# A change to a kernel

A Trainium2 kernel in Tile. Each change is traced through the code before it is run; then its result is given, and at the end why.

## The inputs

From the reference program:

~~~python
D_MODEL = 2048
BATCH = 1
SEQ = 256
DEPTH = 2
DIFF_HEADS = 8
DIFF_HEAD_DIM = 64
DIFF_WIDTH = DIFF_HEADS * 2 * DIFF_HEAD_DIM
PARTIAL_ROPE_DIM = DIFF_HEAD_DIM // 4
MLA_HEADS = 8
MLA_Q_RANK = 512
MLA_KV_RANK = 256
MLA_NOPE_DIM = 128
MLA_ROPE_DIM = 64
MLA_V_DIM = 128
MLA_WIDTH = MLA_HEADS * MLA_V_DIM
IN_SIZES = (DIFF_WIDTH, DIFF_WIDTH, DIFF_WIDTH, MLA_Q_RANK, MLA_KV_RANK, MLA_ROPE_DIM, D_MODEL, D_MODEL)
IN_COLS = 3 * DIFF_WIDTH + MLA_Q_RANK + MLA_KV_RANK + MLA_ROPE_DIM + 2 * D_MODEL
D_FF = -((-8 * D_MODEL) // (3 * 256)) * 256
PLE_DIM = 256
ROPE_THETA = 500000.0
Q_BLOCK = 128
NORM_EPS = 1e-6
SUBLN_EPS = 1e-5
kernel_name = 'hybrid_diffattn_mla_gated_encoder'
_drawn_inputs = setup_inputs
def setup_inputs(seed: int = 0) -> dict:
    key = jax.random.key(seed)
    ks = iter(jax.random.split(key, 32))
    f32 = jnp.float32
    def w(shape, fan_in):
        return jax.random.normal(next(ks), shape, f32) * (fan_in ** -0.5)
    def gain(shape):
        return 1.0 + 0.02 * jax.random.normal(next(ks), shape, f32)
    x = jax.random.normal(next(ks), (BATCH, SEQ, D_MODEL), f32)
    p = jax.random.normal(next(ks), (DEPTH, BATCH, SEQ, PLE_DIM), f32)
    offsets = jax.random.randint(next(ks), (BATCH, 1), 0, SEQ, dtype=jnp.int32)
    positions = jnp.arange(SEQ, dtype=jnp.int32)[None, :] + offsets
    return {
        'x': x,
        'p': p,
        'positions': positions,
        'g_mix': gain((DEPTH, D_MODEL)),
        'w_in': w((DEPTH, D_MODEL, IN_COLS), D_MODEL),
        'lambda_q1': 0.1 * jax.random.normal(next(ks), (DEPTH, DIFF_HEAD_DIM), f32),
        'lambda_k1': 0.1 * jax.random.normal(next(ks), (DEPTH, DIFF_HEAD_DIM), f32),
        'lambda_q2': 0.1 * jax.random.normal(next(ks), (DEPTH, DIFF_HEAD_DIM), f32),
        'lambda_k2': 0.1 * jax.random.normal(next(ks), (DEPTH, DIFF_HEAD_DIM), f32),
        'g_subln': gain((DEPTH, 2 * DIFF_HEAD_DIM)),
        'g_q_latent': gain((DEPTH, MLA_Q_RANK)),
        'w_q_up': w((DEPTH, MLA_Q_RANK, MLA_HEADS * (MLA_NOPE_DIM + MLA_ROPE_DIM)), MLA_Q_RANK),
        'g_kv_latent': gain((DEPTH, MLA_KV_RANK)),
        'w_kv_up': w((DEPTH, MLA_KV_RANK, MLA_HEADS * (MLA_NOPE_DIM + MLA_V_DIM)), MLA_KV_RANK),
        'w_branch_diff': w((DEPTH, DIFF_WIDTH, D_MODEL), DIFF_WIDTH),
        'w_branch_mla': w((DEPTH, MLA_WIDTH, D_MODEL), MLA_WIDTH),
        'w_out': w((DEPTH, D_MODEL, D_MODEL), D_MODEL),
        'g_ffn': gain((DEPTH, D_MODEL)),
        'w_gate_up': w((DEPTH, D_MODEL, 2 * D_FF), D_MODEL),
        'w_down': w((DEPTH, D_FF, D_MODEL), D_FF),
        'w_ple_in': w((DEPTH, PLE_DIM, D_MODEL), PLE_DIM),
        'g_ple': gain((DEPTH, D_MODEL)),
        'w_ple_gate': w((DEPTH, D_MODEL, D_MODEL), D_MODEL),
        'g_final': gain((D_MODEL,)),
    }
def setup_inputs(seed=0):
    import zlib
    import numpy as np
    out = dict(_drawn_inputs(seed))
    spreads = {}
    factors = {'g_mix': 3.196,
     'g_subln': 5.048,
     'g_q_latent': 8.0,
     'g_kv_latent': 8.0,
     'g_ffn': 3.364,
     'g_ple': 153.422,
     'g_final': 23.891}
    for name, (base, spread) in spreads.items():
        noise = np.random.default_rng([zlib.crc32(name.encode()), seed]).standard_normal(out[name].shape)
        drawn = base * np.exp(spread * noise) if base else spread * noise
        out[name] = jnp.asarray(drawn.astype(out[name].dtype))
    for name, factor in factors.items():
        out[name] = (out[name] * factor).astype(out[name].dtype)
    return out
~~~

## The kernel

This version passes the check below.

~~~python
import itertools
import math
from contextlib import ExitStack
import numpy as np
import concourse.bass as bass
import concourse.tile as tile
from concourse import mybir
from concourse._compat import with_exitstack
from concourse.masks import make_identity
F32 = mybir.dt.float32
F32R = mybir.dt.float32r
I32 = mybir.dt.int32
AF = mybir.ActivationFunctionType
ALU = mybir.AluOpType
AX = mybir.AxisListType
P = 128
T = 256
DM = 2048
NC = DM // P
DEPTH = 2
DH = 8
MH = 8
QR = 512
KVR = 256
DFF = 5632
NF = DFF // P
PLE = 256
THETA = 500000.0
EPS = 1e-6
SUB_EPS = 1e-5
MLA_SCALE = (128 + 64) ** -0.5
FF_PARTS = ((0, 14), (14, 28), (28, 44))
PT = 8
W_BUFS = 4
WARM = 8
BOTH = 6
PAD = 96 - 64 - 8
STEP = 48
FIRST = 7
NO_SYNC = mybir.DependencyInfo(mybir.DependencyClass.NoSync, mybir.DependencyReason.DATA)
TWO_PI = 2.0 * math.pi
C1 = 6.28125
C2 = float(np.float32(math.floor((TWO_PI - C1) * 2.0**20) / 2.0**20))
C3 = float(np.float32(TWO_PI - C1 - C2))
ROUND = 12582912.0
PI_IN = float(np.nextafter(np.float32(math.pi), np.float32(0)))
@with_exitstack
def encoder(ctx, tc, x, p, positions, cols, lams, wq, wk, wv, wcq, wckv, wkr, wga, wgb,
            w_q_up, w_kn, w_v, w_bd, w_bm, w_out, w_gate, w_up, w_down, w_pin, w_pg, rope_c, out):
    nc = tc.nc
    V, A, PE = nc.vector, nc.scalar, nc.tensor
    PSUM = bass.MemoryType.PSUM
    pool = lambda name, bufs=1, **k: ctx.enter_context(tc.tile_pool(name=name, bufs=bufs, **k))
    const = pool("const")
    wts = pool("wts")
    tmp = pool("tmp")
    stat = pool("stat")
    ps_mm = pool("ps_mm", 4, space=PSUM)
    ps_s = pool("ps_s", 2, space=PSUM)
    ps_at = pool("ps_at", 2, space=PSUM)
    def scratch(tag, bufs, n=T):
        return tmp.tile([P, n], F32, tag=tag, name=tag, bufs=bufs)
    def bank(ps=ps_at, tag="at", name="at", shape=(P, 2 * T)):
        return ps.tile(list(shape), F32, tag=tag, name=name)
    def tt(o, a, b, op):
        return V.tensor_tensor(out=o, in0=a, in1=b, op=op)
    def stt(o, a, s, b, op0, op1):
        return V.scalar_tensor_tensor(out=o, in0=a, scalar=s, in1=b, op0=op0, op1=op1)
    def ts(o, a, s1, s2, op0, op1=ALU.bypass):
        return V.tensor_scalar(out=o, in0=a, scalar1=s1, scalar2=s2, op0=op0, op1=op1)
    ua = [const.tile([P, 2 * T], F32R, name=f"ua{j}") for j in range(NC)]
    ub = [const.tile([P, 2 * T], F32R, name=f"ub{j}") for j in range(NC)]
    def slot(name):
        return lambda j, dt=F32: const.tile([P, 2, T], dt, tag=f"{name}{j}", name=f"{name}{j}")
    fa, fb, fc = slot("fa"), slot("fb"), slot("fc")
    def operand(t):
        return t.rearrange("p c t -> p (c t)")
    xT = const.tile([P, NC, T], F32, name="xT")
    gcol = const.tile([P, cols.shape[1] + PAD], F32, name="gcol")[:, : cols.shape[1]]
    rc = const.tile([P, rope_c.shape[1]], F32, name="rc")
    nc.scalar.dma_start(gcol, cols)
    off = {}
    at = 0
    for name, n in COLS:
        off[name] = at
        at += n
    def g(name, i=0):
        return gcol[:, off[name] + i : off[name] + i + 1]
    ident = const.tile([P, P], F32, name="ident")
    make_identity(nc, ident)
    ones_r = const.tile([P, P], F32R, name="ones")
    ones = ones_r.bitcast(F32)
    V.memset(ones, 1.0)
    times = const.tile([P, 6], F32, name="times")
    for k in range(6):
        nc.gpsimd.memset(times[:, k : k + 1], 64.0 * 0.25 ** (k % 3) * (EPS if k > 2 else 1.0 / DM))
    halves = rc[:, 4 : 4 + P]
    aside = [fa(j) for j in range(5)]
    posi = aside[0][:, 0, :].bitcast(I32)
    posf = aside[0][:, 1, :]
    def tables():
        V.tensor_copy(posf, posi)
        got = []
        for i, name in enumerate("pm"):
            ang, k, r, a = (aside[j + i][:, m, :] for j in (1, 3) for m in range(2))
            ts(ang, posf, rc[:, 2 * i : 2 * i + 1], None, ALU.mult)
            ts(k, ang, 1.0 / TWO_PI, ROUND, ALU.mult, ALU.add)
            ts(k, k, ROUND, None, ALU.subtract)
            stt(r, k, -C1, ang, ALU.mult, ALU.add)
            stt(r, k, -C2, r, ALU.mult, ALU.add)
            stt(r, k, -C3, r, ALU.mult, ALU.add)
            ts(r, r, PI_IN, -PI_IN, ALU.min, ALU.max)
            stt(a, r, -1.0, r, ALU.mult, ALU.min)
            ts(a, a, math.pi / 2, None, ALU.add)
            cs = const.tile([P, T], F32, name="cos_" + name)
            sn = const.tile([P, T], F32, name="sin_" + name)
            A.activation(cs, a, AF.Sin)
            A.activation(sn, r, AF.Sin)
            ts(sn, sn, rc[:, 2 * i + 1 : 2 * i + 2], None, ALU.mult)
            got += [cs, sn]
        return got
    neg_lam = const.tile([P, DEPTH], F32, name="neg_lam")
    gsub = const.tile([P, DEPTH], F32, name="gsub")
    lam_s = const.tile([P, DEPTH, 2], F32, name="lam_s")
    lam_in = tmp.tile([P, 2, T], F32, tag="E", name="lam_in", bufs=2).rearrange("p l (f d) -> p l f d", f=4)
    def small_loads():
        for o, i in (
            (rc, rope_c),
            (posi, positions.to_broadcast([P, T])),
            (lam_in, lams.to_broadcast([P, DEPTH * 256]).rearrange("p (l f d) -> p l f d", l=DEPTH, f=4)),
        ):
            tc.keep_in_program_order(nc.sync.dma_start(o, i))
    def lambdas():
        prs = fb(2)
        for i in range(DEPTH):
            lam_init = 0.8 - 0.6 * math.exp(-0.3 * i)
            pr = prs[:, i, :128].rearrange("p (f d) -> p f d", f=2)
            tt(pr, lam_in[:, i, 0:2, :], lam_in[:, i, 2:4, :], ALU.mult)
            V.tensor_reduce(out=lam_s[:, i, :], in_=pr, axis=AX.X, op=ALU.add)
            A.activation(lam_s[:, i, :], lam_s[:, i, :], AF.Exp)
            tt(neg_lam[:, i : i + 1], lam_s[:, i, 1:2], lam_s[:, i, 0:1], ALU.subtract)
            ts(neg_lam[:, i : i + 1], neg_lam[:, i : i + 1], -lam_init, None, ALU.add)
            ts(gsub[:, i : i + 1], g("g_subln", i), 1.0 - lam_init, None, ALU.mult)
    def piece(src, n, high=0, low=0):
        w = wts.tile([P, PT * P], F32, tag="w32", name="w32", bufs=W_BUFS)
        lo = wts.tile([P, PT * P + 64], F32R, tag="wlo", name="wlo", bufs=3)[:, low : low + PT * P]
        if not step:
            step.append(wts.tile([P, STEP], F32, tag="step", name="step", bufs=1))
            nc.gpsimd.memset(step[0], 0.0)
        hi = wts.tile([P, PT * P + 64], F32R, tag="whi", name="whi", bufs=3)[:, high : high + PT * P]
        m = n * P
        dst = w[:, :m]
        if len(src.shape) == 3:
            dst = dst.rearrange("p (a b) -> p a b", a=src.shape[1])
        nc.sync.dma_start(dst, src)
        last_split[:] = A.activation(hi[:, :m], w[:, :m], AF.Copy), tt(lo[:, :m], w[:, :m], hi[:, :m].bitcast(F32), ALU.subtract)
        if chores:
            with after_splits():
                chores.pop(0)()
        return hi, lo
    def squared(c):
        for j in range(c // 2, c // 2 + 2):
            sq0.append(fb(j))
            A.activation(sq0[j], xT[:, 2 * j : 2 * j + 2, :], AF.Square)
            if j:
                tt(sq0[0], sq0[0], sq0[j], ALU.add)
    last_split, last_mm, chores, sq0, step = [], [], [], [], []
    def after_splits():
        stack = ExitStack()
        for i in last_split:
            stack.enter_context(tc.issue_after(i.ins))
        return stack
    def emit(acc, hi, lo, at, us, first, last, inside=None):
        for j, u in enumerate(us):
            s, start, stop = slice((at + j) * P, (at + j + 1) * P), first and j == 0, last and j == len(us) - 1
            lead = PE.matmul(acc, hi[:, s], u, start=start, stop=False)
            if inside and inside[0] == j:
                with tc.issue_after(lead.ins):
                    inside[1]()
            rest = PE.matmul(acc[:, T:], lo[:, s], u[:, :T], start=False, stop=stop)
            if inside and inside[0] == j:
                tc.keep_in_program_order(rest)
    def product(src, us, inside=None):
        acc = bank(ps_mm, "mm", "mm")
        n = len(us)
        for a in range(0, n, PT):
            m = min(PT, n - a)
            hi, lo = piece(src[:, a * P : (a + m) * P], m)
            emit(acc, hi, lo, 0, us[a : a + m], a == 0, a + m == n, inside and (inside[0] - a, inside[1]))
        return acc
    def pair(src, us):
        n = len(us)
        hi, lo = piece(src.rearrange("n p m -> p n m"), 2 * n)
        for j in range(2):
            acc = bank(ps_mm, "mm", "mm")
            emit(acc, hi, lo, j * n, us, True, True)
            yield acc
    def joined(acc, o=None):
        t = scratch("join", 3)
        A.activation(t, acc[:, T:], AF.Copy)
        o = scratch("a", 4) if o is None else o
        tt(o, acc[:, :T], t, ALU.add)
        return o
    def split(u, src, gain=None):
        hi, lo = u[:, :T], u[:, T:]
        if gain is None:
            return A.activation(hi, src, AF.Copy), tt(lo, src, hi.bitcast(F32), ALU.subtract)
        return A.activation(hi, src, AF.Copy, scale=gain), stt(lo, src, gain, hi.bitcast(F32), ALU.mult, ALU.subtract)
    def rsqrt(src, n, eps, width):
        v, y, a = (stat.tile([P, 2 * DH], F32, tag="r" + s, name="r" + s, bufs=2)[:, :width] for s in "vya")
        ts(v, src, 1.0 / n, eps, ALU.mult, ALU.add)
        ts(y.bitcast(I32), v.bitcast(I32), -0.5, 1597463007.0, ALU.mult, ALU.add)
        for _ in range(3):
            stt(a, y, -0.5, y, ALU.mult, ALU.mult)
            tt(a, a, v, ALU.mult)
            stt(y, a, 1.5, y, ALU.add, ALU.mult)
        return y
    def rsqrt_column(src, y, tag):
        c = stat.tile([P, 3], F32, tag="c" + tag, name="c" + tag, bufs=1)
        h = stat.tile([P, 1], F32, tag="h" + tag, name="h" + tag, bufs=1)
        yield stt(c, times[:, :3], src, times[:, 3:], ALU.mult, ALU.add)
        yield ts(y.bitcast(I32), c[:, 0:1].bitcast(I32), -0.5, 1597463007.0 - 2.0**31, ALU.mult, ALU.add)
        for k in range(3):
            yield stt(h, y, c[:, k : k + 1], y, ALU.mult, ALU.mult)
            yield stt(y, h, -3.0, y, ALU.add, ALU.mult)
    def square_into(acc, src, first):
        if first:
            A.activation(acc, src, AF.Square)
        else:
            sq = scratch("sq", 2)
            A.activation(sq, src, AF.Square)
            tt(acc, acc, sq, ALU.add)
    def in_parts(sums):
        u = stat.tile([P, 2 * T], F32R, tag="sums", name="sums", bufs=1)
        split(u, sums)
        return u
    def row_norm(u):
        s = bank()
        for j in range(2):
            PE.matmul(s[:, :T], ones_r, u[:, j * T : (j + 1) * T], start=j == 0, stop=j == 1)
        v, a = (scratch("sh", 2) for _ in range(2))
        y = stat.tile([P, T], F32, tag="row", name="row", bufs=2)
        ts(v, s[:, :T], 1.0 / DM, EPS, ALU.mult, ALU.add)
        ts(y.bitcast(I32), v.bitcast(I32), -0.5, 1597463007.0, ALU.mult, ALU.add)
        for _ in range(3):
            stt(a, y, -0.5, y, ALU.mult, ALU.mult)
            tt(a, a, v, ALU.mult)
            stt(y, a, 1.5, y, ALU.add, ALU.mult)
        return y
    def column(row):
        t = scratch("sh", 2)
        c = stat.tile([P, 2], F32, tag="rcol", name="rcol", bufs=1)
        for b in range(2):
            tt(t[:, b * P : (b + 1) * P], row[:, b * P : (b + 1) * P], ident, ALU.mult)
        V.tensor_reduce(out=c, in_=t.rearrange("p (b t) -> p b t", b=2), axis=AX.X, op=ALU.add)
        return c
    def norm(sums, n):
        s = bank()
        for j, a in enumerate(sums):
            for b in range(2):
                PE.matmul(s[:, b : b + 1], a[:, b * P : (b + 1) * P], ones[:, 0:1], start=j + b == 0, stop=j + b == len(sums))
        return rsqrt(s[:, 0:2], n, EPS, 2)
    def spread(col, copied=True):
        s = bank()
        for b in range(2):
            PE.matmul(s[:, b * P : (b + 1) * P], col[:, b : b + 1].to_broadcast([P, P]), ident, start=b == 0, stop=b == 1)
        if not copied:
            return s[:, :T]
        row = stat.tile([P, T], F32, tag="row", name="row", bufs=2)
        A.activation(row, s[:, :T], AF.Copy)
        return row
    def normed(sums, *products):
        rows, parts = [], in_parts(sums)
        inside = (13, lambda: rows.append(row_norm(parts))), None, None
        got = [joined(product(w, us, inside=i)) for (w, us), i in zip(products, inside)]
        return rows[0], got
    def squares():
        return stat.tile([P, T], F32, tag="ssq", name="ssq", bufs=2)
    def stream(us, gain):
        acc = squares()
        def add(c):
            split(us[c], xT[:, c, :], g(gain, c))
            square_into(acc, xT[:, c, :], c == 0)
        return acc, add
    def accumulate(n, acc):
        tt(xT[:, n, :], xT[:, n, :], acc[:, :T], ALU.add)
        tt(xT[:, n, :], xT[:, n, :], acc[:, T:], ALU.add)
    krs = [const.tile([P, 2 * T], F32R, name=f"kr{j}") for j in range(2)]
    for t in krs:
        nc.gpsimd.memset(t.bitcast(F32), 0.0)
    def rotated(a, c_, s_, o=None):
        if o is None:
            r = bank()[:, :T]
            PE.matmul(r, halves, a, start=True, stop=True)
        else:
            r = a
        t = scratch("sh", 2)
        V.stream_shuffle(t, r, SWAP16)
        tt(t, t, s_, ALU.mult)
        tt(a, r, c_, ALU.mult)
        tt(a, a, t, ALU.add)
        if o is None:
            for j, t in enumerate(krs):
                split(t[64 * j : 64 * j + 64], a[64 * j : 64 * j + 64])
        else:
            split(o, a)
    def narrow(src, us):
        acc = bank(ps_mm, "mm", "mm")
        w = wts.tile([P, PT * P], F32, tag="w32", name="w32", bufs=W_BUFS)
        nc.sync.dma_start(w, src)
        w = w.rearrange("p (c m) -> p c m", m=64)
        for a in range(0, NC, PT):
            both = wts.tile([P, PT * P + 64], F32R, tag="whi", name="whi", bufs=3)[:, : PT * P]
            hi, lo = (both.rearrange("p (c f m) -> p c f m", f=2, m=64)[:, :, f, :] for f in range(2))
            part = w[:, a : a + PT, :]
            A.activation(hi, part, AF.Copy)
            tt(lo, part, hi.bitcast(F32), ALU.subtract)
            for j in range(PT):
                PE.matmul(acc, both[:, j * P : (j + 1) * P], us[a + j], start=a + j == 0, stop=a + j == NC - 1)
        return acc
    def three(q, k):
        return [(q[:, :T], k[:, T:]), (q[:, T:], k[:, :T]), (q[:, :T], k[:, :T])]
    def scores(*maps):
        Ss = [bank(ps_s, "S", "S", (P, 2, T)) for _ in maps]
        for b in range(2):
            for j in range(len(maps[0])):
                for S, pairs in reversed(list(zip(Ss, maps))):
                    q, k = pairs[j]
                    PE.matmul(S[:, b, :], q[:, b * P : (b + 1) * P], k, start=j == 0, stop=j == len(pairs) - 1)
        return Ss
    def exps(S, E, scale):
        nm, sm, rs = (stat.tile([P, 2], F32, tag=t, name=t, bufs=4) for t in ("nm", "sm", "rsum"))
        V.tensor_reduce(out=nm, in_=S, axis=AX.X, op=ALU.max, negate=True)
        ts(nm, nm, scale, None, ALU.mult)
        for b in range(2):
            last_exp[0] = A.activation(E[:, b, :], S[:, b, :], AF.Exp, bias=nm[:, b : b + 1], scale=scale, accum_out=sm[:, b : b + 1])
        V.reciprocal(out=rs, in_=sm)
        return rs
    def turned(W, parts=False):
        tp = bank(shape=(P, 2, T))
        for kb in range(2):
            for b in range(2):
                PE.transpose(tp[:, kb, b * P : (b + 1) * P], W[:, b, kb * P : (kb + 1) * P], ident)
        wt = [tmp.tile([P, 2, T], F32R if parts else F32, tag="wt", name="wt", bufs=4) for _ in range(1 + parts)]
        A.activation(wt[0], tp, AF.Copy)
        if not parts:
            return wt[0]
        tt(wt[1], tp, wt[0].bitcast(F32), ALU.subtract)
        return wt
    def head(vals, kb, h):
        return vals[:, kb, h // 4, (h % 4) * P : (h % 4 + 1) * P]
    def weights(tag="E", dt=F32):
        return tmp.tile([P, 2, T], dt, tag=tag, name=tag, bufs=2)
    last_exp = [None]
    SWAP16 = [(j + 16) % 32 for j in range(32)]
    ROPE16 = [(j + 8) if j < 8 else (j - 8) if j < 16 else j for j in range(32)]
    def values(src, us, load=None):
        vals = stat.tile([P, 2, 2, 512], F32, tag="vals", name="vals", bufs=1)
        n = len(us)
        order = [(half, a, 2) for half in range(2) for a in range(0, n, 2)]
        if load:
            order = [(half, a, 1) for a in range(BOTH) for half in range(2)] + [(0, a, 1) for a in range(BOTH, n)] + [(1, a, 2) for a in range(BOTH, n, 2)]
        banks = {}
        for half, a, m in order:
            if a == 0:
                banks[half] = [bank(ps_mm, "mm", "mmv") for _ in range(2)]
            if load and not half and (a < BOTH or a % 2 == 0):
                load(a, 1 if a < BOTH else 2)
            hi, lo = piece(src[half][:, a * 512 : (a + m) * 512], 4 * m, 32, 16)
            for j in range(m):
                s = slice(j * 512, (j + 1) * 512)
                for b in range(2):
                    xh = us[a + j][:, b * P : (b + 1) * P]
                    xl = us[a + j][:, T + b * P : T + (b + 1) * P]
                    PE.matmul(banks[half][b], xh, hi[:, s], start=a + j == 0, stop=False)
                    PE.matmul(banks[half][b], xl, hi[:, s], start=False, stop=False)
                    last_mm[:] = [PE.matmul(banks[half][b], xh, lo[:, s], start=False, stop=a + j == n - 1)]
            if half or a + m < n:
                yield
            if a + m == n:
                for b in range(2):
                    A.activation(vals[:, b, half, :], banks[half][b], AF.Copy)
                if not half:
                    yield vals
    A.activation(lam_s[:, 0, :], ones[:, 0:2], AF.Copy)
    warm = bank()
    for _ in range(WARM):
        PE.matmul(warm[:, :P], ones, ones, start=True, stop=True)
    def load(c, m):
        tc.keep_in_program_order(nc.sync.dma_start(xT[:, c : c + m, :], x[:, c : c + m, :]))
        for j in range(c, c + m):
            split(ua[j], xT[:, j, :], g("g_mix0", j))
    for L in range(DEPTH):
        steps = values(wv[L], ua, None if L else load)
        for vd in steps:
            if L == 0 and vd is not None:
                chores.extend(lambda c=c: squared(c) for c in range(0, NC, 4))
                next(steps)
                small_loads()
                for _ in range(3):
                    next(steps)
                with after_splits():
                    tt(sq0[0][:, 0, :], sq0[0][:, 0, :], sq0[0][:, 1, :], ALU.add)
                    parts_ = in_parts(sq0[0][:, 0, :])
                    R = row_norm(parts_)
                    next(steps)
                    rcol = column(R)
                    cos_p, sin_p, cos_m, sin_m = tables()
                    lambdas()
                break
            if L:
                parts_ = in_parts(acc)
                next(steps)
                R = row_norm(parts_)
                next(steps)
                rcol = column(R)
                break
        for v in steps:
            vd = vd if v is None else v
        for b in range(2):
            ts(vd[:, b], vd[:, b], rcol[:, b : b + 1], None, ALU.mult)
        cr, sr, crm, srm = (t[:, j, :] for t in (fc(0), fc(1)) for j in range(2))
        for o, t in ((cr, cos_p), (sr, sin_p), (crm, cos_m), (srm, sin_m)):
            tt(o, t, R, ALU.mult)
        qk = [(ub[h], operand(fa(h, F32R))) for h in range(DH)]
        def queries_keys(h, *inside):
            for which, w in enumerate((wq, wk)):
                a = joined(product(w[L, h], ua, inside=(8, inside[which]) if inside else None))
                sh = scratch("sh", 2)
                V.stream_shuffle(sh, a, ROPE16)
                tt(sh, sh, sr, ALU.mult)
                tt(a, a, cr, ALU.mult)
                tt(a, a, sh, ALU.add)
                split(qk[h][which], a)
        cq, ckv = ub[8:12], ub[12:14]
        qn, kn, qr = [], [], ub[14:]
        def latent(us, w, raws):
            ss = squares()
            for c in range(len(us)):
                tt(raws[c], joined(product(w[L, c], ua)), R, ALU.mult)
                square_into(ss, raws[c], c == 0)
            return ss
        def latent_norm(us, gain, raws, col):
            rl = spread(col)
            for c in range(len(us)):
                stt(raws[c], raws[c], g(f"{gain}{L}", c), rl, ALU.mult, ALU.mult)
                split(us[c], raws[c])
        def keys_up(n):
            for acc in pair(w_kn[L, n : n + 2], ckv):
                kn.append(operand(fb(len(kn), F32R)))
                split(kn[-1], joined(acc))
        def queries_up(n):
            for acc in pair(w_q_up[L, n : n + 2], cq):
                if n < MH:
                    qn.append(operand(fa(len(qn), F32R)))
                    split(qn[-1], joined(acc))
                else:
                    if n > MH:
                        qr.append(operand(fc(len(qr) - 2, F32R)))
                    at = qr[len(qr) - 1] if n > MH else qr[ropes[0]]
                    rotated(joined(acc), cos_m, sin_m, at)
                    ropes[0] += 1
        ropes = [0]
        raws = [t[:, m, :] for t in (fb(5), fb(6), fb(7)) for m in range(2)]
        rq, rkv = raws[:4], raws[4:]
        skv = latent(ckv, wckv, rkv)
        sq = latent(cq, wcq, rq)
        lcols = []
        queries_keys(0, lambda: lcols.append(norm([skv], KVR)), lambda: lcols.append(norm([sq], QR)))
        queries_keys(1, lambda: latent_norm(ckv, "g_kv_latent", rkv, lcols[0]), lambda: latent_norm(cq, "g_q_latent", rq, lcols[1]))
        def beside():
            for h in range(2, DH):
                if h < 6:
                    keys_up(2 * h - 4)
                elif h == 7:
                    rotated(joined(narrow(wkr[L], ua)), crm, srm)
                yield
                queries_keys(h)
                yield
            settle(0)
            for n in (8, 0, 2, 10):
                gate(wga, gate_a, next(todo))
                queries_up(n)
                yield
            settle(4)
            for n in (4, 6):
                gate(wga, gate_a, next(todo))
                queries_up(n)
            gate(wga, gate_a, next(todo))
        def gate(w, store, n):
            tt(store(n), joined(product(w[L, n], ua)), R, ALU.mult)
        def gate_a(n):
            if n < FIRST:
                return gate_tile(n)
            if n % 2 == 0 or n == FIRST:
                gas.append(fa(n // 2))
            return gas[-1][:, n % 2, :]
        def gate_tile(n):
            if n == len(early):
                early.append(scratch("sq", 2) if n < 2 else scratch("sig", 2) if n < 4 else stat.tile([P, T], F32, tag=f"early{n}", name=f"early{n}", bufs=1))
            return early[n]
        def gate_b(n):
            if n % 2 == 0:
                gbs.append(fb(n // 2))
            return gbs[n // 2][:, n % 2, :]
        gas, gbs, early = [], [], []
        todo = iter(range(2 * NC))
        def fill_gate():
            n = next(todo)
            gate(*((wga, gate_a, n) if n < NC else (wgb, gate_b, n - NC)))
        def sigmoid(sg):
            si = A.activation(sg, sg, AF.Sigmoid)
            tc.add_manual_dep(si.ins, last_exp[0].ins.name, NO_SYNC, reason="one change of tables")
        fill = beside()
        od, ods = [], ub[:8]
        ssd = stat.tile([P, 2 * DH], F32, tag="ssd", name="ssd", bufs=1)
        def diff_weights(h):
            q, k = qk[h]
            E = [weights(), weights("E1")]
            halves = [slice(c * 64, (c + 1) * 64) for c in range(2)]
            r = [exps(S, e, 0.125) for S, e in zip(scores(*(three(q[d], k[d]) for d in halves)), E)]
            ts(r[1], r[1], neg_lam[:, L : L + 1], None, ALU.mult)
            for b in range(2):
                A.activation(E[0][:, b, :], E[0][:, b, :], AF.Copy, scale=r[0][:, b : b + 1])
                stt(E[0][:, b, :], E[1][:, b, :], r[1][:, b : b + 1], E[0][:, b, :], ALU.mult, ALU.add)
            return E[0]
        def diff_out(h, W):
            wt = turned(W)
            yield
            o = bank()
            for b in range(2):
                for kb in range(2):
                    PE.matmul(o[:, b * P : (b + 1) * P], wt[:, kb, b * P : (b + 1) * P], head(vd, kb, h), start=kb == 0, stop=kb == 1)
            f = fa(h)
            od.append(f[:, 0, :])
            A.activation(od[h], o[:, :T], AF.Copy)
            for b in range(2):
                A.activation(f[:, 1, :P], od[h][:, b * P : (b + 1) * P], AF.Square, accum_out=ssd[:, 2 * h + b : 2 * h + b + 1])
        def settle(h0):
            rd = rsqrt(ssd[:, 2 * h0 : 2 * h0 + 8], P, SUB_EPS, 8)
            for h in range(h0, h0 + 4):
                t = bank()
                for b in range(2):
                    o, j = od[h][:, b * P : (b + 1) * P], 2 * (h - h0) + b
                    ts(o, o, rd[:, j : j + 1], None, ALU.mult)
                    PE.transpose(t[:, b * P : (b + 1) * P], o, ident)
                split(ods[h], t[:, :T], gsub[:, L : L + 1])
        def pipelined(weigh, put, heads, step):
            W = weigh(0)
            for h in range(heads):
                step()
                nxt = weigh(h + 1) if h + 1 < heads else None
                out = put(h, W)
                next(out)
                step()
                next(out, None)
                W = nxt
        pipelined(diff_weights, diff_out, DH, lambda: next(fill, None))
        for _ in fill:
            pass
        vm, = (v for v in values(w_v[L], ckv) if v is not None)
        oms = ub[8:]
        def mla_weights(h):
            E = weights()
            S, = scores(three(qn[h], kn[h]) + three(qr[h // 2], krs[h % 2]))
            r = exps(S, E, MLA_SCALE)
            for b in range(2):
                ts(E[:, b, :], E[:, b, :], r[:, b : b + 1], None, ALU.mult)
            return E
        def mla_out(h, W):
            v = head(vm, slice(None), h)
            vs = weights("E1", F32R)
            vh, vl = vs[:, :, :P], vs[:, :, P:]
            A.activation(vh, v, AF.Copy)
            tt(vl, v, vh.bitcast(F32), ALU.subtract)
            wh, wl = turned(W, True)
            yield
            o = bank()
            for kb in range(2):
                for j, (a, b) in enumerate(((vh, wh), (vh, wl), (vl, wh))):
                    PE.matmul(o[:, :T], a[:, kb, :], b[:, kb, :], start=kb + j == 0, stop=kb + j == 3)
            split(oms[h], o[:, :T])
        pipelined(mla_weights, mla_out, MH, fill_gate)
        for n in todo:
            gate(wgb, gate_b, n - NC)
        ms, merged = ua, []
        for n in range(NC):
            ga = early[n] if n < FIRST else gas[n // 2 - FIRST // 2][:, n % 2, :]
            gb = gbs[n // 2][:, n % 2, :]
            with ExitStack() as stack:
                if n > 1:
                    stack.enter_context(tc.issue_after(merged[n - 2].ins))
                sigmoid(ga)
                sigmoid(gb)
            yd = joined(product(w_bd[L, n], ods))
            tt(yd, yd, ga, ALU.mult)
            ym = joined(product(w_bm[L, n], oms))
            tt(ym, ym, gb, ALU.mult)
            tt(yd, yd, ym, ALU.add)
            merged.append(split(ms[n], yd)[0])
        acc, add = stream(ub, f"g_ffn{L}")
        for n in range(NC):
            accumulate(n, product(w_out[L, n], ms))
            add(n)
        R, pre = normed(acc, (w_gate[L, 0], ub), (w_up[L, 0], ub), (w_gate[L, 1], ub))
        pT, es = ua[14:], []
        raw = fb(0)
        nc.scalar.dma_start(raw, p[L])
        for c in range(2):
            split(pT[c], raw[:, c, :])
        for part, (f0, f1) in enumerate(FF_PARTS):
            for f in range(f0, f1):
                a = pre.pop(0) if pre else joined(product(w_gate[L, f], ub))
                tt(a, a, R, ALU.mult)
                s = scratch("sig", 2)
                A.activation(s, a, AF.Sigmoid)
                tt(a, a, s, ALU.mult)
                tt(a, a, R, ALU.mult)
                b = pre.pop(0) if pre else joined(product(w_up[L, f], ub))
                tt(b, b, a, ALU.mult)
                split(ua[f - f0], b)
            last = part == len(FF_PARTS) - 1
            if last:
                acc, add = stream(ub, f"g_ple{L}")
            for n in range(NC):
                accumulate(n, product(w_down[L, n][:, f0 * P : f1 * P], ua[: f1 - f0]))
                if part == 1 and n % 2 == 0:
                    es.append(fa(n // 2))
                    for j, acc_ in enumerate(pair(w_pin[L, n : n + 2], pT)):
                        joined(acc_, es[-1][:, j, :])
                if last:
                    add(n)
        R, pre = normed(acc, *((w_pg[L, n], ub) for n in range(3)))
        final = L == DEPTH - 1
        if final:
            acc = squares()
            def add(n):
                square_into(acc, xT[:, n, :], n == 0)
                A.activation(xT[:, n, :], xT[:, n, :], AF.Copy, scale=g("g_final", n))
        else:
            acc, add = stream(ua, f"g_mix{L + 1}")
        for n in range(NC - 2 * final):
            a = pre.pop(0) if pre else joined(product(w_pg[L, n], ub))
            tt(a, a, R, ALU.mult)
            s = scratch("sig", 2)
            A.activation(s, a, AF.Sigmoid)
            tt(s, s, es[n // 2][:, n % 2, :], ALU.mult)
            tt(xT[:, n, :], xT[:, n, :], s, ALU.add)
            add(n)
    def halves_of(t):
        return t.rearrange("p (h t) -> p h t", h=2)
    ends = (NC - 2, NC - 1)
    whole = {NC - 2: PT, NC - 1: 1}
    parts, banks, tiles_ = {}, {}, {}
    def matmul(*args, **kw):
        return tc.keep_in_program_order(PE.matmul(*args, **kw))
    for n in ends:
        parts[n] = [piece(w_pg[L, n][:, a * P : (a + PT) * P], PT) for a in (0, PT)]
        m = banks[n, 0] = bank(ps_mm, "mm", "mm")
        for j, u in enumerate(ub):
            w, (hi, lo) = slice(j % PT * P, (j % PT + 1) * P), parts[n][j // PT]
            if j < whole[n]:
                matmul(m, hi[:, w], u, start=j == 0, stop=False)
            else:
                matmul(halves_of(m)[:, :, :P], hi[:, w], halves_of(u)[:, :, :P], start=False, stop=False)
            matmul(m[:, T:], lo[:, w], u[:, :T], start=False, stop=j == NC - 1)
    for n in ends:
        m = banks[n, 1] = bank(ps_mm, "mm", "mm")
        for j in range(whole[n], NC):
            w = slice(j % PT * P, (j % PT + 1) * P)
            matmul(halves_of(m[:, :T]), parts[n][j // PT][0][:, w], halves_of(ub[j])[:, :, P:], start=j == whole[n], stop=j == NC - 1)
        tiles_[n] = [scratch(tag, bufs) for tag, bufs in (("join", 3), ("a", 4), ("sig", 2))]
    gains = []
    sqs = [scratch("sq", 2) for _ in range(2)]
    cols_ = [stat.tile([P, 1], F32, tag=f"fin{b}", name=f"fin{b}", bufs=1) for b in range(2)]
    def features(n, b):
        t = slice(b * P, (b + 1) * P)
        m, (rest, *buffers) = banks[n, 0], tiles_[n]
        a, s = (x[:, t] for x in buffers)
        first = n == NC - 2
        if b == 0:
            A.activation(rest if first else rest[:, :P], m[:, T:] if first else m[:, T : 3 * P], AF.Copy)
            if first:
                yield tt(rest, m[:, :T], rest, ALU.add)
                yield tt(a, rest[:, :P], R[:, t], ALU.mult)
            else:
                yield tt(a, m[:, :P], rest[:, :P], ALU.add)
                yield tt(a, a, R[:, t], ALU.mult)
        else:
            if not first:
                yield tt(rest[:, P:], m[:, P:T], rest[:, P:], ALU.add)
            m = banks[n, 1]
            yield tt(a, m[:, P:T], rest[:, P:], ALU.add)
            yield tt(a, m[:, :P], a, ALU.add)
            yield tt(a, a, R[:, t], ALU.mult)
        sigmoid_ = A.activation(s, a, AF.Sigmoid)
        if b == 0 and not first:
            with tc.issue_after(sigmoid_.ins):
                A.activation(rest[:, P:], m[:, 3 * P :], AF.Copy)
        yield tt(s, s, es[n // 2][:, n % 2, t], ALU.mult)
        x_ = xT[:, n, t]
        i = tt(x_, x_, s, ALU.add)
        A.activation(sqs[b][:, n % 2 * P : (n % 2 + 1) * P], x_, AF.Square)
        gains.append(A.activation(x_, x_, AF.Copy, scale=g("g_final", n)))
        yield i
    def transposed(b, q, into, c0=0, c1=4):
        for c in range(c0, c1):
            tc.keep_in_program_order(PE.transpose(into[:, c * P : (c + 1) * P], xT[:, 4 * q + c, b * P : (b + 1) * P], ident))
        return into
    def factors(b):
        s = bank()
        for j, a in enumerate((acc[:, b * P : (b + 1) * P], sqs[b][:, :P], sqs[b][:, P:])):
            matmul(s[:, 0:1], a, ones[:, 0:1], start=j == 0, stop=j == 2)
        return rsqrt_column(s[:, 0:1], cols_[b], f"fin{b}")
    def scaled(o, src, col, engine):
        if engine is A:
            A.activation(o, src, AF.Copy, scale=col)
        else:
            ts(o, src, col, None, ALU.mult)
    def store(b, q, srcs, col, engines):
        o = wts.tile([P, PT * P], F32, tag="w32", name="w32", bufs=W_BUFS)[:, : len(srcs) * 2 * T]
        for k, (src, engine) in enumerate(zip(srcs, engines)):
            scaled(o[:, k * 2 * T : (k + 1) * 2 * T], src, col, engine)
        tc.keep_in_program_order(nc.sync.dma_start(out[b, :, q * 2 * T : (q + len(srcs)) * 2 * T], o))
    def S_bank():
        return operand(bank(ps_s, "S", "S", (P, 2, T)))
    def mm_bank():
        return bank(ps_mm, "mm", "mm")
    def steps(which, n):
        for _ in range(n):
            tc.keep_in_program_order(next(which))
    for _ in features(NC - 2, 0):
        pass
    first, second, third = features(NC - 1, 0), features(NC - 2, 1), features(NC - 1, 1)
    for which, n in ((first, 2), (second, 1), (first, 2), (second, 2), (third, 3)):
        steps(which, n)
    column = factors(0)
    for which, n in ((column, 2), (third, 1), (column, 2), (second, 1), (column, 1), (second, 1), (column, 1), (third, 1), (column, 1), (third, 1), (column, 1)):
        steps(which, n)
    t0 = [transposed(0, q, get()) for q, get in enumerate((S_bank, S_bank, mm_bank, mm_bank))]
    t1 = [transposed(1, q, mm_bank()) for q in range(2)]
    steps(factors(1), 8)
    t1.append(transposed(1, 2, bank()))
    store(0, 0, t0[:1], cols_[0], (A,))
    with tc.issue_after(gains[-1].ins):
        for q, m in ((1, 1), (2, 2)):
            store(0, q, t0[q : q + m], cols_[0], (A, A))
    t1.append(transposed(1, 3, S_bank()))
    for q in (0, 2):
        store(1, q, t1[q : q + 2], cols_[1], (V, A))
COLS = [("g_mix0", 16), ("g_mix1", 16), ("g_ffn0", 16), ("g_ffn1", 16), ("g_ple0", 16), ("g_ple1", 16), ("g_final", 16),
        ("g_q_latent0", 4), ("g_q_latent1", 4), ("g_kv_latent0", 2), ("g_kv_latent1", 2), ("g_subln", 2)]
LATENT_ORDER = [q // 32 * 16 + q % 16 + q % 32 // 16 * 32 for q in range(64)]
def rope_constants():
    c = np.zeros((P, 4 + P), np.float32)
    f32 = np.float32
    for base, dim in ((0, 16), (2, 64)):
        inv = f32(THETA) ** (-np.arange(0, dim, 2, dtype=f32) / f32(dim))
        for q in range(P):
            d = q % 64 if dim < 64 else LATENT_ORDER[q % 64]
            if d < dim:
                c[q, base] = inv[d % (dim // 2)]
                c[q, base + 1] = -1.0 if d < dim // 2 else 1.0
    for q in range(P):
        for m in (q, q ^ 64):
            c[q, 4 + m] = 1.0
    return c
def tiles(w):
    d, k, n = w.shape
    w = w.reshape(d, k // P, P, n // P, P).transpose(0, 3, 2, 1, 4)
    return np.ascontiguousarray(w).reshape(d, n // P, P, k)
def wide(w):
    d, k, n = w.shape
    w = w.reshape(d, k // P, P, n // 512, 512).transpose(0, 3, 2, 1, 4)
    return np.ascontiguousarray(w).reshape(d, n // 512, P, k // P * 512)
def columns(v):
    return v.reshape(-1, P).T
def laid_out(a):
    a = {k: np.asarray(v) for k, v in a.items()}
    w_in = a["w_in"]
    cut = np.cumsum([0, 1024, 1024, 1024, QR, KVR, 64, DM, DM])
    z = [w_in[:, :, cut[j] : cut[j + 1]] for j in range(8)]
    up = a["w_q_up"].reshape(DEPTH, QR, MH, 192)
    kv = a["w_kv_up"].reshape(DEPTH, KVR, MH, 256)
    flat = lambda w: w.reshape(w.shape[0], w.shape[1], -1)
    named = {f"{n}{i}": a[n][i] for n in ("g_mix", "g_ffn", "g_ple", "g_q_latent", "g_kv_latent") for i in range(DEPTH)}
    named["g_final"] = a["g_final"]
    named["g_subln"] = a["g_subln"]
    return {
        "x": np.ascontiguousarray(a["x"][0].T.reshape(NC, P, T).transpose(1, 0, 2)),
        "p": np.ascontiguousarray(a["p"][:, 0].transpose(0, 2, 1).reshape(DEPTH, 2, P, T).transpose(0, 2, 1, 3)),
        "positions": np.ascontiguousarray(a["positions"]),
        "cols": np.ascontiguousarray(np.concatenate([columns(named[n]) for n, _ in COLS], axis=1)),
        "lams": np.ascontiguousarray(np.stack([a["lambda_q1"], a["lambda_q2"], a["lambda_k1"], a["lambda_k2"]], axis=1).reshape(1, -1)),
        "wq": tiles(z[0]), "wk": tiles(z[1]), "wv": wide(z[2]), "wcq": tiles(z[3]), "wckv": tiles(z[4]),
        "wkr": np.ascontiguousarray(z[5][:, :, LATENT_ORDER].reshape(DEPTH, NC, P, 64).transpose(0, 2, 1, 3)).reshape(DEPTH, P, NC * 64), "wga": tiles(z[6]), "wgb": tiles(z[7]),
        "w_q_up": tiles(np.concatenate([flat(up[..., :128]), flat(up[..., 128:][..., LATENT_ORDER])], axis=2)),
        "w_kn": tiles(flat(kv[..., :128])), "w_v": wide(flat(kv[..., 128:])),
        "w_bd": tiles(a["w_branch_diff"]), "w_bm": tiles(a["w_branch_mla"]), "w_out": tiles(a["w_out"]),
        "w_gate": tiles(a["w_gate_up"][:, :, :DFF]), "w_up": tiles(a["w_gate_up"][:, :, DFF:]),
        "w_down": tiles(a["w_down"]), "w_pin": tiles(a["w_ple_in"]), "w_pg": tiles(a["w_ple_gate"]),
        "rope_c": rope_constants(),
    }
def kernel(**inputs):
    import concourse.bacc as bacc
    from concourse.bass_utils import run_bass_kernel_spmd
    nc = bacc.Bacc("TRN2", target_bir_lowering=False, num_devices=1, dynamic_dma_scratch_size=8192)
    arrays, args = {}, []
    for name, a in laid_out(inputs).items():
        arrays[f"in_{name}"] = a
        args.append(nc.dram_tensor(f"in_{name}", a.shape, mybir.dt.from_np(a.dtype), kind="ExternalInput").ap())
    args.append(nc.dram_tensor("out_y", (2, P, DM), F32, kind="ExternalOutput").ap())
    with tile.TileContext(nc, schedule_with_timeline_sim=True) as tc:
        encoder(tc, *args)
    r = run_bass_kernel_spmd(nc, [arrays], core_ids=[0])
    y = r.results[0]["out_y"]
    return np.ascontiguousarray(y).reshape(1, T, DM)
~~~

## The check

Each version is built for the chip and then run in the instruction-level simulator with its race detector on. The run must end, and the outputs must be finite and agree with the reference within bounds. A version can fail by a data race, a semaphore race, a deadlock, NaN or inf, wrong values, a read of memory that it has not written, or a refusal by the build. The simulator fills memory that was never written with NaN and refuses most reads of bytes that still belong to an earlier tile. Tile gives a tile its slot at its first write; tiles of one tag take their slots in the order in which the code first writes them, while other ready work may be reordered; a deadlock over slots is found when the kernel is built. The race detector takes semaphore waits and drains, with what follows from them, as order. Queue order serves between TensorE's matmuls and transposes, except in the row-tile case below; on another engine it does not order a compute instruction's write after an earlier compute instruction's read, whatever the distance. It also counts as data races, when nothing orders them, two engines on one PSUM bank and 32-partition quadrant, reads included; two matmuls from different row tiles of one tiling mode into one bank and quadrant; and two Pool instructions in which different Q7 cores both read or both write the same 16 partitions, the cores being counted from each operand's start partition. A wait on an engine's compute instruction covers its earlier compute instructions. Most reads of SBUF or PSUM bytes last written under another tensor's name are refused, padding included.

## Change 1, to the kernel above

~~~diff
--- before.py
+++ after.py
@@ -331,9 +331,13 @@
     def exps(S, E, scale):
         nm, sm, rs = (stat.tile([P, 2], F32, tag=t, name=t, bufs=4) for t in ("nm", "sm", "rsum"))
         V.tensor_reduce(out=nm, in_=S, axis=AX.X, op=ALU.max, negate=True)
-        ts(nm, nm, scale, None, ALU.mult)
+        if isinstance(scale, float):
+            ts(nm, nm, scale, None, ALU.mult)
+        else:
+            tt(nm, nm, scale, ALU.mult)
         for b in range(2):
-            last_exp[0] = A.activation(E[:, b, :], S[:, b, :], AF.Exp, bias=nm[:, b : b + 1], scale=scale, accum_out=sm[:, b : b + 1])
+            factor = scale if isinstance(scale, float) else scale[:, b : b + 1]
+            last_exp[0] = A.activation(E[:, b, :], S[:, b, :], AF.Exp, bias=nm[:, b : b + 1], scale=factor, accum_out=sm[:, b : b + 1])
         V.reciprocal(out=rs, in_=sm)
         return rs
     def turned(W, parts=False):
@@ -425,7 +429,7 @@
         qk = [(ub[h], operand(fa(h, F32R))) for h in range(DH)]
         def queries_keys(h, *inside):
             for which, w in enumerate((wq, wk)):
-                a = joined(product(w[L, h], ua, inside=(8, inside[which]) if inside else None))
+                a = joined(product(w[L, h], ua, inside=(8, inside[which]) if inside and inside[which] else None))
                 sh = scratch("sh", 2)
                 V.stream_shuffle(sh, a, ROPE16)
                 tt(sh, sh, sr, ALU.mult)
@@ -434,11 +438,13 @@
                 split(qk[h][which], a)
         cq, ckv = ub[8:12], ub[12:14]
         qn, kn, qr = [], [], ub[14:]
-        def latent(us, w, raws):
+        def latent(us, w, raws=None, gain=None):
             ss = squares()
             for c in range(len(us)):
-                tt(raws[c], joined(product(w[L, c], ua)), R, ALU.mult)
-                square_into(ss, raws[c], c == 0)
+                a = joined(product(w[L, c], ua))
+                raw = raws[c] if raws else a
+                tt(raw, a, R, ALU.mult)
+                square_into(ss, raw, c == 0)
             return ss
         def latent_norm(us, gain, raws, col):
             rl = spread(col)
@@ -460,14 +466,17 @@
                     at = qr[len(qr) - 1] if n > MH else qr[ropes[0]]
                     rotated(joined(acc), cos_m, sin_m, at)
                     ropes[0] += 1
-        ropes = [0]
-        raws = [t[:, m, :] for t in (fb(5), fb(6), fb(7)) for m in range(2)]
-        rq, rkv = raws[:4], raws[4:]
+        def queries_scale(col):
+            qscale.append(stat.tile([P, 2], F32, tag="qscale", name="qscale", bufs=1))
+            ts(qscale[0], col, MLA_SCALE, None, ALU.mult)
+        ropes, qscale = [0], []
+        rkv = [fb(7)[:, m, :] for m in range(2)]
         skv = latent(ckv, wckv, rkv)
+        rq = [t[:, m, :] for t in (fb(5), fb(6)) for m in range(2)]
         sq = latent(cq, wcq, rq)
         lcols = []
-        queries_keys(0, lambda: lcols.append(norm([skv], KVR)), lambda: lcols.append(norm([sq], QR)))
-        queries_keys(1, lambda: latent_norm(ckv, "g_kv_latent", rkv, lcols[0]), lambda: latent_norm(cq, "g_q_latent", rq, lcols[1]))
+        queries_keys(0, lambda: lcols.append(norm([skv], KVR)), lambda: queries_scale(norm([sq], QR)))
+        queries_keys(1, lambda: latent_norm(ckv, "g_kv_latent", rkv, lcols[0]), lambda: [split(u, r, g(f"g_q_latent{L}", c)) for c, (u, r) in enumerate(zip(cq, rq))])
         def beside():
             for h in range(2, DH):
                 if h < 6:
@@ -563,7 +572,7 @@
         def mla_weights(h):
             E = weights()
             S, = scores(three(qn[h], kn[h]) + three(qr[h // 2], krs[h % 2]))
-            r = exps(S, E, MLA_SCALE)
+            r = exps(S, E, qscale[0])
             for b in range(2):
                 ts(E[:, b, :], E[:, b, :], r[:, b : b + 1], None, ALU.mult)
             return E
~~~

### Trace

1. The diff, hunk by hunk:
   - `exps`: `scale` may be a [P,2] tile. The `nm` product becomes `tt`, and the Exp takes `scale[:, b : b + 1]`. Touches tags nm, sm, rsum and an S bank.
   - `queries_keys`: also tests `inside[which]`.
   - `latent`: `raws` becomes optional, an unused `gain` is added, and one joined tile gets a name.
   - New `queries_scale` with stat tag `qscale` [P,2], bufs 1. `rkv` becomes `fb(7)` and `rq` becomes `fb(5)`, `fb(6)`, created after the kv latent.
   - The q norm callback now fills `qscale`. The second one splits `rq` with the gain only, without `spread`.
   - `mla_weights` passes `qscale[0]`.

2. Does the algebra survive? Before, cq = raw·g·rl, with rl one number per token. Now cq = raw·g. `queries_up` is linear over features: the w_q_up product, then for rope heads `rotated` with cos_m and sin_m, whose `stream_shuffle` moves partitions (features) and never tokens. The factor of token t therefore comes out of every query entry of t, nope and rope alike. The kr side uses crm and srm, which carry R and not the q factor. The raw still gets `tt(raw, a, R, ALU.mult)`, and `square_into` sums that same raw, so the EPS inside the norm acts on the same number as before.

3. Does column b of `qscale` fit the rows of S? `norm` does `PE.matmul(s[:, b : b + 1], a[:, b * P : (b + 1) * P], ones[:, 0:1])`, which is lhsT.T @ rhs, so partition i of column b is the sum of squares of token b·128+i. `scores` writes `S[:, b, :]` with q columns b·P to (b+1)·P stationary, so partition i of block b is query b·128+i. b=0 covers tokens 0..127 and b=1 covers 128..255 on both sides. Keys lie on the free axis and keep their own kv norm through `latent_norm`. The layout agrees.

4. Softmax. `nm` is the negated row maximum, shape [P,2]. `tt(nm, nm, scale)` multiplies by y·MLA_SCALE column by column. The factor is a positive rsqrt, so the maximum stays the maximum. The Trainium skill's ScalarE page states that an activation computes func(scale·in+bias), and that scale and bias may each be a per-partition pointer operand. Here both are [P,1] fp32 in SBUF, at partition 0. The result is at most about 1 at each element, and sm ≥ about 1, so there is no overflow. Magnitudes: the raws are a few units and the gain about 8, so q is tens of units and the fp32 splits keep their relative error. One rounding has moved from before the products to after them. With large logits the absolute error remains a relative 2^-24 of the logit, the size it had before.

5. Type switch: the diff heads call `exps(S, e, 0.125)`, a Python float, so they take the old path. MLA_SCALE is a float too, but is now used only in `ts(qscale[0], col, MLA_SCALE, None, ALU.mult)`. The new `tt` has both inputs in SBUF, starting in quadrant 0, with equal shapes.

6. Callbacks. For `queries_keys(0, ...)`, which=0 calls norm on skv and which=1 calls `queries_scale`. In `product`, a=0 passes 8 (j runs 0..7, no hit) and a=8 passes 0, a hit at j=0, so each runs once. Who writes `qscale` before its read? VectorE does, during head 0's key product. The first read is `mla_weights(0)`, long after in the code, and Tile adds the wait for ScalarE. `qscale` is a fresh list per layer and holds one tile, so index 0 is this layer's.

7. Slot of `qscale`: one buffer. Layer 0's last read is the Exp of `mla_weights(7)`. Layer 1's first write is coded after that, so the release precedes it in code order and no cycle forms. The y of the q norm sits in tag ry, bufs 2, and is read at once by the `ts`. The kv y waits in the other slot until `spread`. No third `rsqrt` comes before `settle(0)`.

8. The fb slots: does creating `fb(5)` and `fb(6)` later break an order? Their previous tiles are `squared` in layer 0 (j 0..7) and the `gbs` tiles in layer 1, all read earlier in code. The next are kn[5] at `keys_up(4)` (h=4) and kn[6] at `keys_up(6)` (h=5). The last read of rq is the `split` in `queries_keys(1)`, before both. `fb(7)` holds rkv exactly as `raws[4:]` did. No read through a stale handle follows.

9. The new splits run under `issue_after(lead.ins)`, which affects only instructions on the lead's engine. The split uses ScalarE and VectorE, so nothing is bound, and `keep_in_program_order(rest)` stays. The removed `spread` takes away two matmuls, an at bank and a row tile. R holds one of the two row slots and the kv rl the other, so pressure falls. Could writing `cq` earlier race? ub[8:12] are tracked tiles. Their old readers are the previous layer's products, and readers of the new values are in `queries_up`, after `settle(0)`.

10. Space, in bytes with 32-byte rounding:
    - const: ua, ub, fa, fb, xT 114688; fc, trig, krs 12288; small ones 2304; total 129280.
    - wts: 16384 + 13056·2 + 192 = 42688.
    - tmp: E and E1 8192, thirteen scratch tiles 13312, wt 8192; total 29696.
    - stat: vals 8192, early 3072, sums, row, ssq 6144, small ones 1056; total 18464.
    - Sum 220128, plus 32 for `qscale` = 220160. 224 KiB less the 8192 scratch is about 221,000, leaving about 850 spare.

11. Weighing: no fault was followed to a failure. The riskiest new access is `scale[:, b : b + 1]` in the Exp, which needs the right token per partition. It is closed by `norm` and `scores` slicing by the same `b * P`. The tight space sum still fits. The forecast is that the version passes.

Verdict before the run: it passes the check (chance of passing: 93 in 100).

### Result

The version deadlocked.

~~~text
DeadlockException: Deadlock detected!
Tile fb7_668 (needed by I-770, InstTensorTensor from kernel.py::66) is waiting for a slot of tag 'fb7' (without tag= or offset=, a tile's tag is its name) of pool 'const' (bufs=1); all of that tag's slots are held by fb7_667.
Tile whi_1205 (needed by I-1207, InstActivation from kernel.py::156) is waiting for a slot of tag 'whi' (without tag= or offset=, a tile's tag is its name) of pool 'wts' (bufs=3); all of that tag's slots are held by whi_1012, whi_1085, whi_1160.
Tile w32_1401 (needed by I-1404, InstDMACopy from kernel.py::155) is waiting for a slot of tag 'w32' (without tag= or offset=, a tile's tag is its name) of pool 'wts' (bufs=4); all of that tag's slots are held by w32_1203, w32_1225, w32_1304, w32_1379.
If the tiles on a line above must be live at the same time, raise bufs= for their tag or give some of them another tag.
  line 822, in kernel: with tile.TileContext(nc, schedule_with_timeline_sim=True) as tc:
~~~

## Trying a fix

The message has I-770, a tensor_tensor, needing `fb7_668` while `fb7_667` holds the only slot of tag `fb7`. The line `rkv = [fb(7)[:, m, :] for m in range(2)]` sets this off: it calls `fb(7)` once per m, so it makes two tiles. The old `raws` line called it once and sliced that tile; step 8 missed this. `latent` writes `rkv[0]`, then `rkv[1]`. The first tile is last read in `latent_norm`, which needs the norm of `skv`, and that sum includes the square of `rkv[1]`. The second write thus waits on a release that depends on it. The `whi` and `w32` waits are likely the weight stream backed up behind it. A repair must make one tile with two halves; more buffers would cost 2048 bytes. `rq` already binds each tile once.

~~~diff
--- before.py
+++ after.py
@@ -471,5 +471,5 @@
             ts(qscale[0], col, MLA_SCALE, None, ALU.mult)
         ropes, qscale = [0], []
-        rkv = [fb(7)[:, m, :] for m in range(2)]
+        rkv = [t[:, m, :] for t in (fb(7),) for m in range(2)]
         skv = latent(ckv, wckv, rkv)
         rq = [t[:, m, :] for t in (fb(5), fb(6)) for m in range(2)]
~~~

One `fb(7)` call per layer leaves both halves in the single slot, as `raws[4:]` had them, so the second write waits for no release. Space is unchanged. The later creation of `fb(5)` and `fb(6)` follows their old readers, and `qscale` has one tile per layer. What remains is a fault that the deadlock hid, in the per-token Exp scale or its accuracy; the column layout agrees, so that risk is small. Chance of passing: 93 in 100.

The patched version passed the check.

The run confirms that one `fb(7)` tile with two halves breaks the circle, and that the per-token Exp scale, hidden by the deadlock, agrees within bounds; the patched version was not run on a chip. The patch cures the fault for the check, adds no order beyond the original's and gives up no part of the change. That the `whi` and `w32` waits were backlog was marked as likely, and no run tested it separately. The sentence that a repair must make one tile with two halves was too strict: the message also offers another tag for one of the two tiles.

## Why change 1 failed

Same-tag tiles share that tag's buffers, and a slot comes free only after the last use of the tile in it. Each call of the lambda that `slot` returns makes a new `const.tile`, and `pool("const")` gives it one buffer. Before the change, the outer `for t in (fb(5), fb(6), fb(7))` allocated once per tile and the inner loop over `m` only sliced, which kept both halves in one slot.

On a chip. The build stops while the instructions are being ordered, so no program exists and nothing reaches a chip.

The trace in hindsight. Step 8 went wrong. It states "`fb(7)` holds rkv exactly as `raws[4:]` did", and step 1 had already summarised the line as "`rkv` becomes `fb(7)`". Both assumed one tile without evaluating the comprehension.

Step 8 did look at the earlier and later users of tags `fb5` and `fb6`, but for `fb7` it only asserted sameness, and it did not look for two tiles within the new line. Its closing "No read through a stale handle follows" addresses another failure than a wait for a slot. Step 11's "no fault was followed to a failure" rests on that gap.

The space total of step 10, 220160 bytes, holds on a recount. With about 850 bytes spare, a second 2048-byte buffer for the tag would not have fitted. The patched version keeps the pointer scale and `qscale`, and its pass agrees with the algebra of step 2 and the layout of step 3.

To carry over. When a change rewrites a comprehension over tile slices, count how many times the allocating call runs: a call in the element expression makes one tile per trip, and when more tiles of one tag must be live together than the tag has buffers, here two with `bufs=1`, they cannot all get a slot.
